# A change to a kernel

A Trainium2 kernel in raw Bass. Each change is traced through the code before it is run; then its result is given, and at the end why.

## The inputs

From the reference program:

~~~python
D_MODEL = 1024
BATCH = 1
SEQ = 256
DEPTH = 1
N_MIXERS = 4
NORM_EPS = 1e-6
GLA_HEADS = 4
GLA_DK = D_MODEL // 2
GLA_DV = D_MODEL
GLA_RANK = 16
GLA_TAU = 16.0
GLA_CHUNK = 64
GLA_IN = 2 * GLA_DK + 2 * GLA_DV + GLA_RANK
RWKV_HEAD = 64
RWKV_HEADS = D_MODEL // RWKV_HEAD
RWKV_DECAY_RANK = 64
RWKV_A_RANK = 64
RWKV_GATE_RANK = 128
RWKV_GN_EPS = 64e-5
RWKV_SHIFT_MIXES = 6
SB_HEADS = 16
SB_HEAD_DIM = D_MODEL // SB_HEADS
SB_BLOCK = 128
ML_HEADS = 4
ML_DK = D_MODEL // 2
ML_DV = D_MODEL
ML_CHUNK = 64
ML_IN = 2 * ML_DK + 2 * ML_DV + 2 * ML_HEADS
FFN_DIM = 2816
CONV_WIDTH = 3
ATT_HEADS = 8
ATT_HEAD_DIM = 128
KV_LATENT = 256
IDX_HEADS = 8
IDX_DIM = 64
TOPK_MAX = 256
Q_BLOCK = 128
ATT_SCALE = ATT_HEAD_DIM ** -0.5
INDEX_SCALE = (IDX_HEADS ** -0.5) * (IDX_DIM ** -0.5)
DN_HEADS = 8
DN_DK = 128
DN_DV = 128
CONV_WIDTH_2 = 4
CHUNK = 64
N_GROUPS = 4
EXPERTS_PER_GROUP = 8
N_EXPERTS = N_GROUPS * EXPERTS_PER_GROUP
EXPERT_TOPK = 2
EXPERT_FF = 512
MOE_BLOCK = 128
def setup_inputs(seed=0):
    out = dict(first_inputs(seed))
    for name, value in second_inputs(seed + 1).items():
        if name != "x":
            out[name + "_2"] = value
    return out
def setup_inputs(seed=0):
    import zlib
    import numpy as np
    out = dict(_drawn_inputs(seed))
    spreads = {}
    factors = {'l0_gla_out_norm': 2.958,
     'l0_norm2': 2.858,
     'l0_ffn_conv_b': 2.822,
     'b_ada_2': 3.515,
     'kv_norm_g_2': 7.494,
     'dn_norm_g_2': 31.643}
    for name, (base, spread) in spreads.items():
        noise = np.random.default_rng([zlib.crc32(name.encode()), seed]).standard_normal(out[name].shape)
        drawn = base * np.exp(spread * noise) if base else spread * noise
        out[name] = jnp.asarray(drawn.astype(out[name].dtype))
    for name, factor in factors.items():
        out[name] = (out[name] * factor).astype(out[name].dtype)
    return out
~~~

## The kernel

This version passes the check below. Parts that the changes do not touch are left out, as marked.

~~~python
from contextlib import ExitStack
import numpy as np
import concourse.bass as bass
from concourse import mybir
F32 = mybir.dt.float32
I32 = mybir.dt.int32
ALU = mybir.AluOpType
ACT = mybir.ActivationFunctionType
AX_X = mybir.AxisListType.X
P = 128
T = 256
NT = T // P
D = 1024
KD = D // P
HALF = 512
# ... lines 16 to 21 left out
FT = FF // P
# ... lines 23 to 30 left out
NH, NDK = 8, 128
# ... lines 32 to 40 left out
def constant_table():
# ... lines 42 to 64 left out
    parts.append(("first", np.broadcast_to(np.arange(8, 0, -1)[None, :], (P, 8))))
    at = 0
    for name, part in parts:
        CONSTS[name] = (at, part.shape[1])
        at += part.shape[1]
    return np.ascontiguousarray(np.concatenate([x[1].astype(np.float32) for x in parts], axis=1))
CONST_TABLE = constant_table()
NCONST = CONST_TABLE.shape[1]
COLS = {}
# ... lines 74 to 78 left out
def build_program(nc, I, out):
    ctx = ExitStack()
    with ctx:
        def sb(name, shape):
            return ctx.enter_context(nc.sbuf_tensor(name, shape, F32))
        S = {}
# ... lines 85 to 88 left out
        main = sb("main", [P, 24 * U])
# ... lines 90 to 92 left out
        ps = ctx.enter_context(nc.psum_tensor("ps", [P, 8, HALF], F32))
        def unit(i, a=0, b=U):
            return main[:, i * U + a:i * U + b]
# ... lines 96 to 107 left out
        def bank(b, n=1):
            return ps[:, b:b + n, :].rearrange("p b c -> p (b c)")
# ... lines 110 to 114 left out
        sem(*[f"ring{i}_loaded" for i in range(RING)], "chunk_done")
        def chunk(n):
            return main[:, (RING0 + 2 * (n % RING)) * U:(RING0 + 2 * (n % RING) + 2) * U]
        def chunk8(n):
            return chunk(n).rearrange("p (k c) -> p k c", k=KD)
        def wide(w, a, n=HALF):
            return w[:, a:a + n].rearrange("(k p) c -> p k c", p=P)
        CHUNKS = []
        def add_chunk(src, k=KD, n=HALF):
            CHUNKS.append((src, k, n))
            return len(CHUNKS) - 1
        w_gla = I["l0_gla_w_in"]
        C_GLA = [add_chunk(wide(w_gla, HALF * i)) for i in range(6)]
        C_GLA_OUT = [add_chunk(wide(I["l0_gla_w_out"], HALF * i)) for i in range(2)]
        N_FIRST = len(CHUNKS)
        w_in = I["w_in_2"].rearrange("b d n -> (b d) n")
        def latent(w):
            return w.rearrange("b h (c p) d -> p (b h c) d", p=P)
        C_CKV = add_chunk(wide(w_in, 1024, LAT), n=LAT)
        C_KW = add_chunk(wide(w_in, 1792, 72), n=72)
        C_QI = add_chunk(wide(w_in, 1280))
        C_QA = [add_chunk(wide(w_in, 0))]
        C_QA.append(add_chunk(wide(w_in, HALF)))
        C_UK = add_chunk(latent(I["w_uk_2"]), k=16, n=P)
# ... lines 139 to 146 stand in the diff
        C_WO = [add_chunk(wide(I["w_out_2"].rearrange("b d n -> (b d) n"), HALF * i)) for i in range(2)]
        N_SECOND = len(CHUNKS)
        def ring_wait(pe, n):
            pe.wait_ge(S[f"ring{n % RING}_loaded"], 16 * (n // RING + 1))
        def load_ring(sp, n):
            if n >= RING:
                sp.wait_ge(S["chunk_done"], n - RING + 1)
            src, k, c = CHUNKS[n]
            dst = chunk(n)[:, 0:k * c].rearrange("p (k c) -> p k c", k=k)
            sp.dma_start(dst, src).then_inc(S[f"ring{n % RING}_loaded"], 16)
# ... lines 157 to 168 left out
        sq = unit(9)
        w_alow = unit(12, 0, KD * GRANK).rearrange("p (k r) -> p k r", k=KD)
        w_aup, b_alpha = main[0:GRANK, 12 * U + 512:12 * U + 1024], main[0:1, 12 * U + 1024:12 * U + 1536]
        alT = main[0:GRANK, 12 * U + 1536:12 * U + 1792]
        ss, rstd = small[:, 0:16], small[:, 16:32]
        up_w = [unit(12 + s).rearrange("p (k g c) -> p k g c", k=KD, g=2) for s in range(2)]
# ... lines 175 to 180 left out
        ada_w = main[:, 10 * U:12 * U].rearrange("p (k c) -> p k c", k=KD)
# ... lines 182 to 184 left out
        h1T = cols8(2)
        qaT, khT, vh, yaT = cols8(3), cols8(4), rows2(5), cols8(6)
# ... lines 187 to 198 left out
        mixed = cols8(1)
# ... lines 200 to 203 left out
        g_in, beta, soft_g = small[:, 160:176], small[:, 176:192], small[:, 192:208]
# ... lines 205 to 207 left out
        rq, rk = cols8(7), cols8(8)
# ... lines 209 to 214 left out
        dstate, vnew = unit(9, 0, 1024).rearrange("p (h c) -> p h c", h=NH), unit(9, 1024).rearrange("p (h c) -> p h c", h=NH)
# ... lines 216 to 221 left out
        eps_col = small[:, 298:299]
        gate_w, up2_w, down2_w = ([unit(12 + 6 * s + 2 * m, 0, 2 * U) for s in range(2)] for m in range(3))
        h2T = cols8(2)
        w_route = unit(3, 0, KD * (NG + NE)).rearrange("p (k c) -> p k c", k=KD)
        xsel = [unit(6, T * i, T * (i + 1)).rearrange("p (k s) -> p k s", k=KD) for i in range(2)]
# ... lines 227 to 238 left out
        gmax, gsum, top1, top2, ratio, gat1, gat2, first = (unit(5, 320 + 2 * i, 322 + 2 * i) for i in range(8))
        spread = unit(5, 384, 448).rearrange("p (j g i) -> p j g i", j=NT, g=NG)
        chosen, gates_e, rank = (unit(5, 448 + 64 * i, 512 + 64 * i) for i in range(3))
        zero_row = main[0:1, 5 * U + 1024:5 * U + 1152]
        ln_g2, ln_b2 = unit(8, 0, 1024), unit(8, 1024)
        gt_row2 = unit(10, 0, 1024)
        STEPS = {}
        for group, steps in (
            ("gate_sums", (("alow_done", 1), ("alpha_done", 1), ("cum_done", 1))),
            ("gla_inputs", (("alow_copied", 1), ("logs_ready", 1), ("end_diff", 1), ("q_ready", 1), ("k_ready", 2))),
# ... lines 249 to 255 stand in the diff
            for step_name, n in steps:
                STEPS[step_name] = (group, before)
                before += n
        def made(step_name):
            return S[STEPS[step_name][0]]
        def after(step_name, n):
            group, before = STEPS[step_name]
            return S[group], before + n
        sem("x_loaded", "consts_loaded", "cols_loaded", "alpha_loaded", "dve_step", "act_step",
            "rows_scaled", "square_summed", "root_taken", "turned", "turned_copied", "norm_var")
# ... lines 266 to 269 left out
        sem("up0_loaded", "up1_loaded", "down0_loaded", "down1_loaded", "up_done", "down_done", "conv_tap",
            "conv_part", "conv_ready", "gate_sig", "hm_ready", "x2_ready", "fnorm_loaded", "x3_ready", "stored")
        sem("ada_loaded", "ada_done", "mod_ready", "cond_ready", "mod_plus", "x_turned", "h1_ready", "ckv_ready", "ckv_turned", "ckvT_ready",
            "kidx_ready", "widx_ready", "qidx_ready", "rel_done", "rel_ready", "rel_used", "qatt_ready", "kh_ready", "vh_ready",
            "conv2_tap", "conv2_ready", "act_silu2", "att_scores", "att_masked", "att_max",
            "att_exp", "att_prob", "att_turned", "att_probT", "att_pv", "ya_ready", "gate_a_ready", "mixed_a_ready")
        sem("rows_small_loaded",
# ... lines 277 to 283 stand in the diff
        block = ctx.enter_context(nc.Block())
        @block.sync
        def _(sp):
            sp.dma_start(x, I["x"].rearrange("b (j p) d -> p (b j) d", p=P)).then_inc(S["x_loaded"], 16)
            sp.dma_start(consts[:], I["consts"]).then_inc(S["consts_loaded"], 16)
            sp.dma_start(cols[:], I["cols"]).then_inc(S["cols_loaded"], 16)
            with nc.allow_non_contiguous_dma(reason="64-byte rows of the low-rank projection"):
# ... lines 291 to 293 left out
            sp.dma_start(dt_row, I["dt_bias_2"].broadcast_to([P, NH])).then_inc(S["rows_small_loaded"], 16)
            sp.dma_start(alog_row, I["a_log_2"].broadcast_to([P, NH])).then_inc(S["rows_small_loaded"], 16)
# ... lines 296 to 329 left out
            sp.wait_ge(S["dn_o"], 4)
            sp.dma_start(ln_g, I["ln_g_2"][:, 0, :].broadcast_to([P, D])).then_inc(S["ln_gb_loaded"], 16)
            sp.dma_start(ln_b, I["ln_b_2"][:, 0, :].broadcast_to([P, D])).then_inc(S["ln_gb_loaded"], 16)
# ... lines 333 to 337 left out
            def load_matrix(e, s, m):
                w, name, k = ((gate_w, "w_gate_2", KD), (up2_w, "w_up_2", KD), (down2_w, "w_down_2", 4))[m]
# ... lines 340 to 343 left out
            sp.wait_ge(S["chunk_done"], N_SECOND - 3)
            load_matrix(1, 1, 1)
            sp.wait_ge(S["chunk_done"], N_SECOND - 2)
            load_matrix(1, 1, 2)
            sp.wait_ge(S["mixed_ready"], 2)
            load_matrix(0, 0, 0)
            sp.wait_ge(S["chunk_done"], N_SECOND - 1)
            load_matrix(0, 0, 2)
            sp.wait_ge(S["chunk_done"], N_SECOND)
            load_matrix(1, 1, 0)
            def load_expert(e, s, done):
                sp.wait_ge(S["expert_done"], done)
# ... lines 356 to 365 left out
        def _(pe):
            def turn_rows(src, banks, done):
                for j in range(NT):
                    for kk in range(2):
                        for q in range(4):
                            m = pe.transpose(ps[:, banks[2 * j + kk], q * P:(q + 1) * P],
                                             src[:, j, (4 * kk + q) * P:(4 * kk + q + 1) * P], ident)
                        m.then_inc(S[done] if done in S else made(done), 1)
            def project_cols(n, banks, lhs=None, first=0, tiles=4, act=None):
                for m4 in range(tiles):
                    for k in range(KD):
                        m = pe.matmul(ps[:, banks[m4 // 2], (m4 % 2) * T:(m4 % 2) * T + T],
                                      chunk8(n)[:, k, m4 * P:(m4 + 1) * P], act[:, k, :], start=(k == 0), stop=(k == KD - 1))
                m.then_inc(S["chunk_done"], 1)
            def project_rows(n, banks, act):
                for j in range(NT):
                    for k in range(KD):
                        m = pe.matmul(ps[:, banks[j], :], act[:, k, j * P:(j + 1) * P], chunk8(n)[:, k, :],
                                      start=(k == 0), stop=(k == KD - 1))
                m.then_inc(S["chunk_done"], 1)
# ... lines 386 to 390 left out
            for k in range(KD):
                m = pe.matmul(ps[0:GRANK, 4, 0:T], w_alow[:, k, :], hT[:, k, :], start=(k == 0), stop=(k == KD - 1))
            m.then_inc(made("alow_done"), 1)
            ring_wait(pe, 0)
            project_cols(0, (0, 1), act=hT)
# ... lines 396 to 400 left out
            ring_wait(pe, 1)
            project_cols(1, (2, 3), act=hT)
# ... lines 403 to 407 left out
            ring_wait(pe, 2)
            project_rows(2, (4, 7), hT)
            ring_wait(pe, 3)
            pe.wait_ge(*after("q_ready", 1))
            project_rows(3, (0, 1), hT)
            ring_wait(pe, 4)
            pe.wait_ge(S["v_copied"], 2)
            project_rows(4, (4, 7), hT)
            ring_wait(pe, 5)
# ... lines 417 to 461 left out
            ring_wait(pe, 6)
            project_rows(6, (2, 4), yT)
            ring_wait(pe, 7)
# ... lines 465 to 471 left out
            def ff_up(i, s, free):
# ... lines 473 to 475 left out
                for g in range(2):
                    for k in range(KD):
                        m = pe.matmul(ps[:, 4 + s, g * T:(g + 1) * T], up_w[s][:, k, g, :], hT[:, k, :],
                                      start=(k == 0), stop=(k == KD - 1))
                m.then_inc(S["up_done"], 1)
            def ff_down(done, loaded, s, last=False):
                pe.wait_ge(S["hm_ready"], done)
# ... lines 483 to 488 left out
            def ada(loaded):
                pe.wait_ge(S["ada_loaded"], loaded)
                for k in range(KD):
                    for q in range(4):
                        m = pe.matmul(ps[q * 32:(q + 1) * 32, 6, 0:P], cond[:, k:k + 1].broadcast_to([P, 32]),
                                      ada_w[:, k, q * P:(q + 1) * P], start=(k == 0), stop=(k == KD - 1))
# ... lines 495 to 516 left out
            def turn_k(src, done):
                for k in range(KD):
                    for j in range(NT):
                        m = pe.transpose(ps[:, 4 + k // 2, (k % 2) * T + j * P:(k % 2) * T + (j + 1) * P], src[:, j, k * P:(k + 1) * P], ident)
                    if k % 2:
                        m.then_inc(S[done] if done in S else made(done), 1)
# ... lines 523 to 527 left out
            ring_wait(pe, C_CKV)
            for j in range(NT):
                for k in range(KD):
                    m = pe.matmul(ps[:, 0, j * LAT:(j + 1) * LAT], h1T[:, k, j * P:(j + 1) * P],
                                  chunk(C_CKV)[:, k * LAT:(k + 1) * LAT], start=(k == 0), stop=(k == KD - 1))
            m.then_inc(S["chunk_done"], 1)
            ring_wait(pe, C_KW)
            kw = chunk(C_KW)[:, 0:KD * 72].rearrange("p (k c) -> p k c", k=KD)
            for k in range(KD):
                pe.matmul(ps[0:IDH, 1, 0:T], kw[:, k, 0:IDH], h1T[:, k, :], start=(k == 0), stop=(k == KD - 1))
            for j in range(NT):
                for k in range(KD):
                    m = pe.matmul(ps[:, 2, j * IH:(j + 1) * IH], h1T[:, k, j * P:(j + 1) * P], kw[:, k, IDH:72],
                                  start=(k == 0), stop=(k == KD - 1))
            m.then_inc(S["chunk_done"], 1)
            ring_wait(pe, C_QI)
            project_cols(C_QI, (4, 5), act=h1T)
# ... lines 545 to 553 left out
            ring_wait(pe, C_QA[0])
            pe.wait_ge(S["widx_ready"], 1)
            project_cols(C_QA[0], (2, 3), act=h1T)
# ... lines 557 to 563 left out
            ring_wait(pe, C_QA[1])
            pe.wait_ge(S["qatt_ready"], 1)
            project_cols(C_QA[1], (2, 3), act=h1T)
            ring_wait(pe, C_UK)
# ... lines 568 to 573 left out
            m.then_inc(S["chunk_done"], 1)
            ring_wait(pe, C_UV)
# ... lines 576 to 579 left out
                    for c in range(2):
                        m = pe.matmul(ps[:, 2 * j + half, :], ckvT[:, c, j * P:(j + 1) * P], uv[:, c, 4 * half:4 * half + 4, :], start=(c == 0), stop=(c == 1))
            m.then_inc(S["chunk_done"], 1)
            pe.wait_ge(S["rel_ready"], 8)
            for i in range(6):
                ring_wait(pe, C_QKVD[i])
                if i >= 2:
# ... lines 587 to 593 stand in the diff
                if n >= 1:
                    pe.wait_ge(S["att_masked"], n)
                for i in range(4):
                    h, w = 4 * g + i, P * (j + 1)
                    m = pe.matmul(ps[:, i // 2, (i % 2) * T:(i % 2) * T + w], qaT[:, h, j * P:(j + 1) * P], khT[:, h, 0:w], start=True, stop=True)
                m.then_inc(S["att_scores"], 1)
            def att_out(n):
                j, g = GROUPS[n]
                pe.wait_ge(S["att_prob"], n + 1)
                if n >= 1:
                    pe.wait_ge(S["att_probT"], n)
                for i in range(4):
                    for s in range(j + 1):
# ... lines 607 to 612 stand in the diff
                    h = 4 * g + i
                    for s in range(j + 1):
                        m = pe.matmul(ps[:, 2 + n % 2, i * P:(i + 1) * P], vh[:, s, h * P:(h + 1) * P], probT[n % 2][:, i, s, :],
# ... lines 616 to 641 stand in the diff
                    pe.wait_ge(*after("ab_y", 1))
# ... lines 643 to 654 stand in the diff
                                  g_in[:, j * 8 + h:j * 8 + h + 1].broadcast_to([P, P]), const("upto"), start=True, stop=True)
            m.then_inc(made("GB_done"), 1)
            pe.wait_ge(*after("gcols_ready", 1))
            for h in range(NH):
                for j in range(NT):
                    m = pe.matmul(ps[:, h // 2, (h % 2) * T + j * P:(h % 2) * T + (j + 1) * P],
                                  beta[:, j * 8 + h:j * 8 + h + 1].broadcast_to([P, P]), ident, start=True, stop=True)
# ... lines 662 to 669 left out
            pe.wait_ge(*after("eGB_ready", 1))
# ... lines 671 to 674 left out
            for j in range(NT):
                for h in range(NH):
# ... lines 677 to 679 left out
            for j in range(NT):
                for h in range(NH):
# ... lines 682 to 684 left out
            for i in range(2):
                ring_wait(pe, C_Z[i])
                project_rows(C_Z[i], (4 + i, 6 + i), h1T)
# ... lines 688 to 711 left out
            def dn_heads(f):
                for h in range(NH):
                    m = f(h)
                return m
            for j in range(NT):
# ... lines 717 to 720 left out
                for half in range(2):
                    c, r = 2 * j + half, half * CH
                    ob = 2 if j == 0 else 6
                    def part(b0, h):
                        return ps[r:r + CH, b0 + h // 4, (h % 4) * P:(h % 4 + 1) * P]
# ... lines 726 to 739 left out
                    dn_heads(lambda h: pe.matmul(part(ob, h), qkT[r:r + CH, 2 * h + j, r:r + CH], vnew[r:r + CH, h, :],
                                                 start=(c == 0 and h % 4 == 0), stop=True, skip_group_check=True)).then_inc(S["dn_o"], 1)
            for i, banks in enumerate(((0, 1), (4, 5))):
                ring_wait(pe, C_GD[i])
                project_cols(C_GD[i], banks, act=h1T)
# ... lines 745 to 748 left out
            for i, banks in enumerate(((2, 3), (6, 7))):
                ring_wait(pe, C_BRD[i])
                project_cols(C_BRD[i], banks, act=ydT)
            pe.wait_ge(S["mixed_ready"], 1)
            for k in range(KD):
                m = pe.matmul(ps[:, 2 + k // 4, (k % 4) * P:(k % 4 + 1) * P], mod[:, 16 + k:17 + k].broadcast_to([P, P]), ident, start=True, stop=True)
            m.then_inc(S["gt_done"], 1)
            pe.wait_ge(S["mixed_ready"], 2)
            for i, banks in enumerate(((0, 4), (1, 5))):
                ring_wait(pe, C_WO[i])
                project_rows(C_WO[i], banks, mixed)
            pe.wait_ge(S["x4_ready"], 2)
# ... lines 761 to 766 left out
            for j in range(NT):
                for k in range(KD):
                    m = pe.matmul(ps[:, 4, j * 36:(j + 1) * 36], h2T[:, k, j * P:(j + 1) * P], w_route[:, k, :], start=(k == 0), stop=(k == KD - 1))
# ... lines 770 to 795 left out
            def turn_selection(src, selected):
                pe.wait_ge(S["selg_ready"], selected)
                for j in range(NT):
                    m = pe.transpose(ps[:, 6, j * P:(j + 1) * P], src[:, j, :], ident)
# ... lines 800 to 810 left out
            def gate_up(s, n):
                pe.wait_ge(S["xs_ready"], n)
                for k in range(KD):
                    for q in range(4):
                        w = (gate_w, up2_w)[q // 2][s].rearrange("p (k c) -> p k c", k=KD)[:, k, (q % 2) * T:(q % 2 + 1) * T]
                        m = pe.matmul(ps[q * SLOTS:(q + 1) * SLOTS, 5, 0:T], xsel[s][:, k, :], w, start=(k == 0), stop=(k == KD - 1))
# ... lines 817 to 871 left out
                pe_expert(NE - 4 + g, g, (NE // 4 - 1) * 96 + (g // 2 + 1) * 48, ahead=(g < 3))
            turn_selection(selg4, pe.snap(blocks) + 2)
            place(y4, pe.snap(blocks))
            pe.drain().then_inc(S["experts_summed"], 1)
            for k in range(KD):
                m = pe.matmul(ps[:, 4 + k // 4, (k % 4) * P:(k % 4 + 1) * P], mod[:, 40 + k:41 + k].broadcast_to([P, P]), ident, start=True, stop=True)
            m.then_inc(S["gt_done"], 1)
# ... lines 879 to 887 stand in the diff
            def norm_root(r, srcs, n):
                add_squares(srcs)
                take_root(r, n)
            def centred_root(n):
                for j in range(NT):
                    act.wait_ge(S["ln_in"], NT * n + j + 1)
                    act.activation(lnt[:, j, :], x[:, j, :], ACT.Copy, accum_out=lsum[:, j:j + 1]).then_inc(S["ln_sum"], 1)
                for j in range(NT):
                    act.wait_ge(S["ln_mean"], NT * n + j + 1)
                    act.activation(lnt[:, j, :], x[:, j, :], ACT.Square, bias=lsum[:, j:j + 1], accum_out=ss[:, j:j + 1]).then_inc(S["square_summed"], 1)
                take_root(6 + n, NT)
# ... lines 899 to 902 left out
            act.activation(soft, z, ACT.Abs).then_inc(S["act_step"], 1)
            act.wait_ge(S["act_step"], 1)
            act.activation(soft, soft, ACT.Exp, scale=-1.0).then_inc(S["act_step"], 1)
            act.wait_ge(S["act_step"], 2)
            act.activation(soft, soft, ACT.Ln, bias=1.0).then_inc(made("alpha_soft"), 1)
# ... lines 908 to 915 left out
            for half, banks in ((0, (4, 7)), (1, (0, 1))):
                act.wait_ge(S["chunk_done"], 3 + half)
                for j in range(NT):
                    act.activation(v_rows[:, j, half * HALF:(half + 1) * HALF], bank(banks[j]), ACT.Copy).then_inc(S["v_copied"], 1)
            for half, banks in ((0, (4, 7)), (1, (2, 3))):
                act.wait_ge(S["chunk_done"], 5 + half)
# ... lines 922 to 933 left out
            def ff_taps(done, s, i):
                act.wait_ge(S["up_done"], done + 1)
                for g in range(2):
                    act.activation(conv[s][:, g, :], ps[:, 4 + s, g * T:(g + 1) * T], ACT.Identity,
                                   scale=cols[:, bass.ds(COLS["conv_w"][0] + 2 * 2 * FT + g * FT + i, 1)],
                                   bias=cols[:, bass.ds(COLS["conv_b"][0] + g * FT + i, 1)]).then_inc(S["conv_tap"], 1)
                act.wait_ge(S["conv_ready"], done + 1)
# ... lines 941 to 950 left out
            for k in range(4):
                act.wait_ge(S["x_turned"], k // 2 + 1)
                act.activation(h1T[:, k, :], ps[:, 4 + k // 2, (k % 2) * T:(k % 2 + 1) * T], ACT.Identity, scale=mod[:, 8 + k:9 + k], bias=mod[:, k:k + 1]).then_inc(S["h1_ready"], 1)
            act.wait_ge(S["chunk_done"], C_CKV + 1)
            norm_root(4, [ps[:, 0, j * LAT:(j + 1) * LAT] for j in range(NT)], NT)
            act.wait_ge(S["chunk_done"], C_KW + 1)
            act.activation(kiT[IDH:P, :], ps[0:IDH, 1, 0:T], ACT.Copy).then_inc(S["kidx_ready"], 1)
            act.wait_ge(S["chunk_done"], C_QI + 1)
            act.activation(qiT.rearrange("p k t -> p (k t)"), bank(4, 2), ACT.Copy).then_inc(S["qidx_ready"], 1)
            for j in range(NT):
# ... lines 961 to 967 left out
                act.wait_ge(S["chunk_done"], C_QA[j] + 1)
                act.activation(qaT[:, 4 * j:4 * j + 4, :].rearrange("p k t -> p (k t)"), bank(2, 2), ACT.Copy).then_inc(S["qatt_ready"], 1)
            act.wait_ge(S["chunk_done"], C_UK + 1)
            for i in range(2):
                act.activation(khT[:, 4 * i:4 * i + 4, :].rearrange("p k t -> p (k t)"), bank(2 * i, 2), ACT.Copy).then_inc(S["kh_ready"], 1)
            act.wait_ge(S["chunk_done"], C_UV + 1)
            for j in range(NT):
                act.activation(vh[:, j, :], bank(2 * j, 2), ACT.Copy).then_inc(S["vh_ready"], 2)
            for n in range(24):
                act.wait_ge(S["chunk_done"], C_QKVD[n // 4] + 1)
                b = 4 + (n // 4) % 2 * 2 + (n % 4) // 2
                act.activation(dnT[:, n, :], ps[:, b, (n % 2) * T:(n % 2 + 1) * T], ACT.Copy,
                               scale=col("dn_conv")[:, 3 * 24 + n:3 * 24 + n + 1]).then_inc(S["conv2_tap"], 1)
# ... lines 981 to 986 stand in the diff
                for i in range(4):
# ... lines 988 to 1001 stand in the diff
            act.activation(rk, kT, ACT.Square).then_inc(made("l2_sq"), 1)
            act.wait_ge(S["chunk_done"], C_AB + 1)
            ab = ps[:, 0, 0:32].rearrange("p (j c) -> p j c", j=NT)
            act.activation(beta.rearrange("p (j c) -> p j c", j=NT), ab[:, :, 8:16], ACT.Sigmoid).then_inc(made("beta_ready"), 1)
            act.wait_ge(*after("ab_y", 1))
            act.activation(soft_g, g_in, ACT.Abs).then_inc(made("ab_abs"), 1)
# ... lines 1008 to 1020 stand in the diff
            act.wait_ge(*after("tail_diff", 1))
            act.activation(tail, tail, ACT.Exp).then_inc(made("G_exp"), 1)
            act.wait_ge(*after("dec_ready", 1))
            act.activation(decay, decay, ACT.Exp).then_inc(made("dec_exp"), 1)
            act.activation(eGB.rearrange("p n c -> p (n c)"), bank(4, 4), ACT.Exp).then_inc(made("eGB_ready"), 1)
            for i in range(2):
                act.wait_ge(S["chunk_done"], C_Z[i] + 1)
                act.wait_ge(*after("qkT_ready", 1))
                for j in range(NT):
                    act.activation(z_rows[:, j, i * HALF:(i + 1) * HALF], bank(4 + i + 2 * j), ACT.Silu).then_inc(S["z_ready"], 1)
            act.wait_ge(*after("X_turned", 1))
            for g in range(4):
                act.activation(X[:, 4 * g:4 * g + 4, :].rearrange("p n c -> p (n c)"), bank(4 + g), ACT.Copy).then_inc(S["X_ready"], 1)
            for n in range(16):
                act.wait_ge(S["X_done"], n + 1)
                g = n % 4
# ... lines 1037 to 1049 stand in the diff
            act.wait_ge(S["x4_ready"], 2)
            for k in range(4):
                act.wait_ge(S["h2_turned"], k // 2 + 1)
                act.activation(h2T[:, k, :], ps[:, 4 + k // 2, (k % 2) * T:(k % 2 + 1) * T], ACT.Identity, scale=mod[:, 32 + k:33 + k],
                               bias=mod[:, 24 + k:25 + k]).then_inc(S["h2_ready"], 1)
            act.wait_ge(S["logits_ready"], 1)
            act.activation(grp[:, :, 4:8], grp[:, :, 0:4], ACT.Exp).then_inc(S["group_exp"], 1)
# ... lines 1057 to 1105 left out
            act.wait_ge(S["gt_done"], 2)
            act.activation(gt_row2, bank(4, 2), ACT.Copy).then_inc(S["gt_ready"], 1)
            centred_root(1)
        @block.vector
        def _(dve):
# ... lines 1111 to 1116 left out
            def norm_scale(r, sums, n, width, eps=RMS_EPS):
                dve.wait_ge(S["square_summed"], sums)
                dve.tensor_scalar(rstd[:, 0:n], ss[:, 0:n], 1.0 / width, eps, ALU.mult, ALU.add).then_inc(S["norm_var"], 1)
# ... lines 1120 to 1124 left out
            def copy_turned(dst, banks, gain, turned, first, done):
                for j in range(NT):
                    for kk in range(2):
                        dve.wait_ge(S[turned], first + 2 * j + kk + 1)
                        dve.tensor_tensor(dst[:, 4 * kk:4 * kk + 4, j * P:(j + 1) * P],
                                          bank(banks[2 * j + kk]).rearrange("p (k t) -> p k t", k=4),
                                          gain[:, 4 * kk:4 * kk + 4].unsqueeze(2).broadcast_to([P, 4, P]), ALU.mult).then_inc(S[done] if done in S else made(done), 1)
# ... lines 1132 to 1174 left out
            for half, banks in ((0, (2, 4)), (1, (3, 7))):
                dve.wait_ge(S["chunk_done"], 7 + half)
# ... lines 1177 to 1183 left out
            def ff_conv(done, s, i, taps):
# ... lines 1185 to 1195 left out
            def ff_mul(done, s, free):
                dve.wait_ge(S["gate_sig"], done + 1)
# ... lines 1198 to 1200 left out
            def take_ada(done):
                dve.wait_ge(S["ada_done"], done)
                dve.tensor_copy(ada_rows, ps[:, 6, 0:P]).then_inc(S["ada_rows_ready"], 1)
            def modulation(i, done):
                dve.wait_ge(S["ada_turned"], done)
# ... lines 1206 to 1232 left out
            for k in range(4, KD):
                dve.wait_ge(S["x_turned"], k // 2 + 1)
                dve.tensor_scalar(h1T[:, k, :], ps[:, 4 + k // 2, (k % 2) * T:(k % 2 + 1) * T], mod[:, 8 + k:9 + k], mod[:, k:k + 1], ALU.mult, ALU.add).then_inc(S["h1_ready"], 1)
# ... lines 1236 to 1240 left out
            dve.wait_ge(S["chunk_done"], C_KW + 1)
# ... lines 1242 to 1271 left out
            for n in range(24):
# ... lines 1273 to 1280 left out
                m.then_inc(S["conv2_ready"], 1)
            for n in range(4):
# ... lines 1283 to 1286 left out
                dve.tensor_tensor(prob[n % 2][:, :, 0:w], bank(0, 2).rearrange("p (h s) -> p h s", h=4)[:, :, 0:w],
                                  keep[:, j, 0:w].unsqueeze(1).broadcast_to([P, 4, w]), ALU.add).then_inc(S["att_masked"], 1)
                dve.wait_ge(S["att_masked"], n + 1)
                step(dve.reduce_max(amax[:, 4 * n:4 * n + 4], prob[n % 2][:, :, 0:w], AX_X))
                dve.tensor_scalar(amax[:, 4 * n:4 * n + 4], amax[:, 4 * n:4 * n + 4], -ATT_SCALE, None, ALU.mult).then_inc(S["att_max"], 1)
                dve.wait_ge(S["att_exp"], 4 * n + 4)
                step(dve.reciprocal(asum[:, 4 * n:4 * n + 4], asum[:, 4 * n:4 * n + 4]))
# ... lines 1294 to 1306 stand in the diff
            per_head = lambda row: row.unsqueeze(1).broadcast_to([P, NT, NH])
            gj = g_in.rearrange("p (j c) -> p j c", j=NT)
            dve.tensor_tensor(gj, ab[:, :, 0:8], per_head(dt_row), ALU.add).then_inc(made("ab_y"), 1)
            dve.wait_ge(*after("ab_y", 1))
            dve.wait_ge(*after("ab_soft", 1))
            dve.wait_ge(*after("ea_ready", 1))
            step(dve.scalar_tensor_tensor(out=g_in, in0=g_in, scalar=0.0, in1=soft_g, op0=ALU.max, op1=ALU.add))
            dve.scalar_tensor_tensor(out=gj, in0=gj, scalar=-1.0, in1=per_head(ea_row), op0=ALU.mult, op1=ALU.mult).then_inc(made("g_ready"), 1)
# ... lines 1315 to 1320 stand in the diff
            dve.tensor_tensor(tail, G_end, G_col, ALU.subtract).then_inc(made("tail_diff"), 1)
            dve.wait_ge(*after("GB_done", 1))
            for n in range(16):
                h, j = n // 2, n % 2
                m = dve.tensor_scalar(decay[:, n, :], ps[:, 4 + n // 4, (n % 4) * P:(n % 4 + 1) * P], G_col[:, j * 8 + h:j * 8 + h + 1], 0.0,
                                      ALU.subtract, ALU.min)
            m.then_inc(made("dec_ready"), 1)
            dve.wait_ge(*after("G_exp", 2))
            step(dve.tensor_tensor(beG, beta, eG, ALU.mult))
            dve.wait_ge(*after("dec_exp", 1))
# ... lines 1331 to 1340 left out
            def rows_times(dst, b0, scal, done):
                for j in range(NT):
                    m = dve.tensor_tensor(dst[:, j, :].rearrange("p (h c) -> p h c", h=NH), bank(b0 + 2 * j, 2).rearrange("p (h c) -> p h c", h=NH),
                                          scal[:, j * 8:(j + 1) * 8].unsqueeze(2).broadcast_to([P, NH, P]), ALU.mult)
                m.then_inc(S[done] if done in S else made(done), 1)
# ... lines 1346 to 1362 left out
            for j in range(NT):
                for half in range(2):
# ... lines 1365 to 1374 left out
                        dve.tensor_copy(dstate.rearrange("p h c -> p (h c)"), bank(4, 2)).then_inc(S["dstate_ready"], 1)
                    else:
                        dve.wait_ge(S["dn_inter"], c)
                        dve.wait_ge(S["dstate_ready"], c)
                        for h in range(NH):
# ... lines 1380 to 1383 left out
            norm_scale(5, 4 * NT + NT * GH + NT * NH, NT * NH, P)
            for j in range(NT):
                for h in range(NH):
# ... lines 1387 to 1391 left out
            for i, b0 in enumerate((2, 6)):
                dve.wait_ge(S["chunk_done"], C_BRD[i] + 1)
# ... lines 1394 to 1396 left out
                step(dve.tensor_tensor(gate_d[:, part, :].rearrange(flat), bank(b0, 2), gate_d[:, part, :].rearrange(flat), ALU.mult))
                dve.tensor_tensor(mixed[:, part, :].rearrange(flat), mixed[:, part, :].rearrange(flat), gate_d[:, part, :].rearrange(flat),
                                  ALU.add).then_inc(S["mixed_ready"], 1)
            def layer_norm(n, banks, waits, gate, sums, params, gain, shift, done):
                for j in range(NT):
# ... lines 1402 to 1405 left out
                    dve.scalar_tensor_tensor(out=x[:, j, :], in0=x[:, j, :], scalar=ALPHA, in1=lnt[:, j, :], op0=ALU.mult, op1=ALU.add).then_inc(S["ln_in"], 1)
                for j in range(NT):
                    dve.wait_ge(S["ln_sum"], NT * n + j + 1)
                    dve.tensor_scalar(lsum[:, j:j + 1], lsum[:, j:j + 1], -1.0 / D, None, ALU.mult).then_inc(S["ln_mean"], 1)
                dve.wait_ge(S["ln_mean"], NT * n + NT)
# ... lines 1411 to 1414 left out
                for j in range(NT):
                    dve.scalar_tensor_tensor(out=x[:, j, :], in0=centred[:, j, :], scalar=rstd[:, j:j + 1], in1=shift, op0=ALU.mult, op1=ALU.add).then_inc(S[done], 1)
            dve.wait_ge(S["gt_ready"], 1)
            SUMS5 = 4 * NT + NT * GH + NT * NH
            layer_norm(0, {(0, 0): 0, (1, 0): 4, (0, 1): 1, (1, 1): 5},
                       [(S["chunk_done"], C_WO[0] + 1), (S["chunk_done"], C_WO[1] + 1)], gt_row, SUMS5 + NT,
                       (S["ln_gb_loaded"], 32), ln_g, ln_b, "x4_ready")
            for k in range(4, KD):
# ... lines 1423 to 1432 left out
            def earliest_max(values, n, top, onehot):
                step(dve.reduce_max(top, values, AX_X))
                step(dve.tensor_tensor(cand[:, :, 0:n], values, wide8(top, n), ALU.is_equal))
                step(dve.tensor_tensor(cand[:, :, 0:n], cand[:, :, 0:n], const("first")[:, 0:n].unsqueeze(1).broadcast_to([P, NT, n]), ALU.mult))
                step(dve.reduce_max(first, cand[:, :, 0:n], AX_X))
                step(dve.tensor_tensor(onehot, cand[:, :, 0:n], wide8(first, n), ALU.is_equal))
# ... lines 1439 to 1460 left out
            for src, dst in ((both8, chosen), (gate8, gates_e)):
                for j in range(NT):
                    m = dve.tensor_tensor(dst[:, j * NE:(j + 1) * NE].rearrange("p (g i) -> p g i", g=NG), src[:, j].unsqueeze(1).broadcast_to([P, NG, EPG]),
# ... lines 1464 to 1540 left out
            dve.wait_ge(S["gt_ready"], 2)
            dve.wait_ge(S["experts_summed"], 1)
            layer_norm(1, {(0, 0): 0, (0, 1): 1, (1, 0): 2, (1, 1): 3}, [(S["gt_ready"], 2), (S["gt_ready"], 2)], gt_row2, SUMS5 + 2 * NT,
                       (S["ln_gb2_loaded"], 32), ln_g2, ln_b2, "x5_ready")
        @block.gpsimd
        def _(pool):
            pool.memset(eps_col, 1e-6).then_inc(S["eps_ready"], 1)
# ... lines 1548 to 1559 left out
            pool.wait_ge(*after("eGB_ready", 1))
# ... lines 1561 to 1579 left out
def kernel(**inputs):
# ... lines 1581 to 1584 left out
    I = {n: nc.dram_tensor(f"in_{n}", a.shape, F32, kind="ExternalInput").ap() for n, a in arrays.items()}
# ... lines 1586 to 1589 left out
~~~

## The check

Each version is built for the chip and then run in the instruction-level simulator with its race detector on. The run must end, and the outputs must be finite and agree with the reference within bounds. A version can fail by a data race, a semaphore race, a deadlock, NaN or inf, wrong values, a read of memory that it has not written, or a refusal by the build. The simulator fills memory that was never written with NaN and refuses most reads of bytes that still belong to an earlier tile.

## Change 1, to the kernel above

~~~diff
--- before.py
+++ after.py
@@ -139,8 +139,8 @@
         C_UV = add_chunk(latent(I["w_uv_2"]), k=16, n=P)
         C_QKVD = [add_chunk(wide(w_in, 1864 + HALF * i)) for i in range(6)]
         C_GA = [add_chunk(wide(w_in, 5976 + HALF * i)) for i in range(2)]
+        C_AB = add_chunk(wide(w_in, 4936, 16), n=16)
         C_BRA = [add_chunk(wide(I["w_br_att_2"].rearrange("b d n -> (b d) n"), HALF * i)) for i in range(2)]
-        C_AB = add_chunk(wide(w_in, 4936, 16), n=16)
         C_Z = [add_chunk(wide(w_in, 4952 + HALF * i)) for i in range(2)]
         C_GD = [add_chunk(wide(w_in, 7000 + HALF * i)) for i in range(2)]
         C_BRD = [add_chunk(wide(I["w_br_dn_2"].rearrange("b d n -> (b d) n"), HALF * i)) for i in range(2)]
@@ -249,7 +249,7 @@
             ("gla_decays", (("alpha_soft", 1), ("cum_ready", 1), ("decays_ready", 2), ("end_decay", 1))),
             ("delta_sums", (("l2_sum", 2), ("gcols_done", 1), ("GB_done", 1), ("bB_done", 1), ("kk_done", 1), ("kq_done", 1), ("k_turned", 1), ("v_turned", 1), ("X_turned", 1), ("w_done", 1))),
             ("delta_ready", (("ab_y", 1), ("g_ready", 1), ("qk_norm", 2), ("gcols_ready", 1), ("tail_diff", 1), ("dec_ready", 1), ("dbeta_ready", 1), ("AT_ready", 1), ("qkT_ready", 1), ("k_rows_ready", 2), ("v_rows_ready", 1))),
-            ("delta_decays", (("l2_sq", 2), ("beta_ready", 1), ("ab_abs", 2), ("ab_soft", 1), ("ea_ready", 1), ("l2_root", 2), ("G_exp", 2), ("dec_exp", 1), ("eGB_ready", 1))),
+            ("delta_decays", (("l2_sq", 2), ("beta_ready", 1), ("ab_abs", 2), ("ea_ready", 1), ("ab_soft", 1), ("l2_root", 2), ("G_exp", 2), ("dec_exp", 1), ("eGB_ready", 1))),
         ):
             sem(group)
             before = 0
@@ -277,7 +277,7 @@
             "qd2_ready", "z_ready",
             "level_masked", "XT_ready", "X_ready", "T1_done", "N1_ready", "X_done", "XT_done", "nw_ready", "u_done",
             "ws_done", "vnew_ready", "dn_inter", "dn_upd", "dstate_ready", "dn_o", "gate_d_ready", "yd_ready", "yd_turned", "ydT_ready",
-            "mixed_ready", "gt_done", "gt_ready", "ln_in", "ln_sum", "ln_mean", "ln_gb_loaded", "x4_ready", "eps_ready")
+            "mixed_ready", "gt_done", "gt_ready", "ln_in", "ln_sum", "ln_mean", "ln_gb_loaded", "x4_ready", "eps_ready", "l2_log")
         sem("route_loaded", "h2_turned", "h2_ready", "logits_done", "logits_ready", "group_exp", "ratio_exp", "ratio_in", "chosen_ready", "ranks_done",
             "tables_ready", "zero_ready", "experts_a_loaded", "experts_b_loaded", "expert_done", "sel_ready", "xs_done", "xs_ready",
             "gate_up_done", "gate_act", "h_ready", "h_turned", "hT_ready", "down2_done", "yexp_ready", "placed", "selg_turned", "selgT_ready", "xs_scaled", "experts_summed", "x5_ready", "ln_gb2_loaded", "xrows_ready", "xs_turned", "selg_ready", "ada_rows_ready", "ada_turned")
@@ -587,7 +587,6 @@
                     pe.wait_ge(S["conv2_ready"], 4 * (i - 1))
                 project_cols(C_QKVD[i], (4, 5) if i % 2 == 0 else (6, 7), act=h1T)
             pe.wait_ge(S["vh_ready"], 4)
-            pe.wait_ge(S["conv2_ready"], 24)
             GROUPS = [(j, g) for j in range(NT) for g in range(2)]
             def att_scores(n):
                 j, g = GROUPS[n]
@@ -607,6 +606,8 @@
                         m = pe.transpose(ps[:, 4 + i // 2, ((i % 2) * 2 + s) * P:((i % 2) * 2 + s + 1) * P], prob[n % 2][:, i, s * P:(s + 1) * P], ident)
                 m.then_inc(S["att_turned"], 1)
                 pe.wait_ge(S["att_probT"], n + 1)
+                if n == 0:
+                    pe.wait_ge(S["gate_a_ready"], 1)
                 if n >= 2:
                     pe.wait_ge(S["ya_ready"], n - 1)
                 for i in range(4):
@@ -616,26 +617,28 @@
                                       start=(s == 0), stop=(s == j))
                 m.then_inc(S["att_pv"], 1)
             att_scores(0)
+            ring_wait(pe, C_GA[0])
+            project_cols(C_GA[0], (2, 3), act=h1T)
+            pe.wait_ge(S["conv2_ready"], 24)
+            ring_wait(pe, C_GA[1])
             for n in range(4):
                 if n + 1 < 4:
                     att_scores(n + 1)
+                for k in range(KD):
+                    m = pe.matmul(ps[:, 6 + n // 2, (n % 2) * T:(n % 2 + 1) * T], chunk8(C_GA[1])[:, k, n * P:(n + 1) * P], h1T[:, k, :],
+                                  start=(k == 0), stop=(k == KD - 1))
+                if n == 3:
+                    m.then_inc(S["chunk_done"], 1)
                 att_out(n)
-            pe.wait_ge(S["att_masked"], 4)
-            pe.wait_ge(S["ya_ready"], 4)
-            for i in range(2):
-                ring_wait(pe, C_GA[i])
-                project_cols(C_GA[i], (2 * i, 2 * i + 1), act=h1T)
-            for i in range(2):
-                ring_wait(pe, C_BRA[i])
-                project_cols(C_BRA[i], (4 + 2 * i, 5 + 2 * i), act=yaT)
             ring_wait(pe, C_AB)
             ab = chunk(C_AB)[:, 0:KD * 16].rearrange("p (k c) -> p k c", k=KD)
-            pe.wait_ge(S["gate_a_ready"], 2)
+            pe.wait_ge(S["att_masked"], 4)
             for j in range(NT):
                 for k in range(KD):
                     m = pe.matmul(ps[:, 0, j * 16:(j + 1) * 16], h1T[:, k, j * P:(j + 1) * P], ab[:, k, :], start=(k == 0), stop=(k == KD - 1))
             m.then_inc(S["chunk_done"], 1)
-            pe.wait_ge(S["mixed_a_ready"], 2)
+            pe.wait_ge(S["gate_a_ready"], 2)
+            pe.wait_ge(S["ya_ready"], 4)
             for i, (r, b0) in enumerate(((rq, 4), (rk, 0))):
                 pe.wait_ge(*after("l2_sq", i + 1))
                 if i == 1:
@@ -643,12 +646,17 @@
                 for b in range(4):
                     m = pe.matmul(bank(b0 + b), const("ones"), r[:, 2 * b:2 * b + 2, :], start=True, stop=True)
                 m.then_inc(made("l2_sum"), 1)
+            pe.wait_ge(S["l2_log"], 1)
+            for i in range(2):
+                ring_wait(pe, C_BRA[i])
+                project_cols(C_BRA[i], (4 + 2 * i, 5 + 2 * i), act=yaT)
             pe.wait_ge(*after("g_ready", 1))
-            pe.wait_ge(*after("l2_root", 2))
+            pe.wait_ge(S["l2_log"], 2)
             for j in range(NT):
                 pe.matmul(ps[:, 0, j * 8:(j + 1) * 8], const("upto"), g_in[:, j * 8:(j + 1) * 8], start=True, stop=True)
                 m = pe.matmul(ps[:, 0, 16 + j * 8:24 + j * 8], const("chunk"), g_in[:, j * 8:(j + 1) * 8], start=True, stop=True)
             m.then_inc(made("gcols_done"), 1)
+            pe.wait_ge(S["mixed_a_ready"], 2)
             for h in range(NH):
                 for j in range(NT):
                     m = pe.matmul(ps[:, 4 + h // 2, (h % 2) * T + j * P:(h % 2) * T + (j + 1) * P],
@@ -879,9 +887,9 @@
         @block.scalar
         def _(act):
             steps = [0]
-            def add_squares(srcs, first=0):
+            def add_squares(srcs, first=0, squares=sq):
                 for i, src in enumerate(srcs, first):
-                    act.activation(sq[:, i * src.shape[-1]:(i + 1) * src.shape[-1]], src, ACT.Square, accum_out=ss[:, i:i + 1]).then_inc(S["square_summed"], 1)
+                    act.activation(squares[:, i * src.shape[-1]:(i + 1) * src.shape[-1]], src, ACT.Square, accum_out=ss[:, i:i + 1]).then_inc(S["square_summed"], 1)
             def take_root(r, n):
                 act.wait_ge(S["norm_var"], r + 1)
                 act.activation(rstd[:, 0:n], rstd[:, 0:n], ACT.Sqrt).then_inc(S["root_taken"], 1)
@@ -981,6 +989,9 @@
             for i in range(3):
                 act.wait_ge(S["conv2_ready"], 8 * (i + 1))
                 act.activation(dnT[:, 8 * i:8 * i + 8, :], dnT[:, 8 * i:8 * i + 8, :], ACT.Silu).then_inc(S["act_silu2"], 1)
+            def gate_a(i, b0):
+                act.wait_ge(S["chunk_done"], C_GA[i] + 1)
+                act.activation(mixed[:, 4 * i:4 * i + 4, :].rearrange("p k t -> p (k t)"), bank(b0, 2), ACT.Sigmoid).then_inc(S["gate_a_ready"], 1)
             for n in range(4):
                 j = n // 2
                 act.wait_ge(S["att_max"], n + 1)
@@ -988,14 +999,14 @@
                     w = P * (j + 1)
                     act.activation(prob[n % 2][:, i, 0:w], prob[n % 2][:, i, 0:w], ACT.Exp, scale=ATT_SCALE, bias=amax[:, 4 * n + i:4 * n + i + 1],
                                    accum_out=asum[:, 4 * n + i:4 * n + i + 1]).then_inc(S["att_exp"], 1)
+                if n == 0:
+                    gate_a(0, 2)
                 act.wait_ge(S["att_turned"], n + 1)
                 if n >= 2:
                     act.wait_ge(S["att_pv"], n - 1)
                 act.activation(probT[n % 2][:, :, 0:j + 1, :].rearrange("p h s q -> p h (s q)"),
                                bank(4, 2).rearrange("p (h c) -> p h c", h=4)[:, :, 0:P * (j + 1)], ACT.Copy).then_inc(S["att_probT"], 1)
-            for i in range(2):
-                act.wait_ge(S["chunk_done"], C_GA[i] + 1)
-                act.activation(mixed[:, 4 * i:4 * i + 4, :].rearrange("p k t -> p (k t)"), bank(2 * i, 2), ACT.Sigmoid).then_inc(S["gate_a_ready"], 1)
+            gate_a(1, 6)
             act.wait_ge(S["att_pv"], 4)
             act.wait_ge(S["eps_ready"], 1)
             act.activation(rq, qT, ACT.Square).then_inc(made("l2_sq"), 1)
@@ -1008,13 +1019,14 @@
             act.wait_ge(*after("ab_abs", 1))
             act.activation(soft_g, soft_g, ACT.Exp, scale=-1.0).then_inc(made("ab_abs"), 1)
             act.wait_ge(*after("ab_abs", 2))
-            act.activation(soft_g, soft_g, ACT.Ln, bias=1.0).then_inc(made("ab_soft"), 1)
             act.wait_ge(S["rows_small_loaded"], 32)
             act.activation(ea_row, alog_row, ACT.Exp).then_inc(made("ea_ready"), 1)
+            act.activation(soft_g, soft_g, ACT.Ln, bias=1.0).then_inc(made("ab_soft"), 1)
             for i, (r, b0) in enumerate(((rq, 4), (rk, 0))):
                 act.wait_ge(*after("l2_sum", i + 1))
-                act.activation(r.rearrange("p k t -> p (k t)"), bank(b0, 4), ACT.Ln, bias=eps_col).then_inc(S["act_step"], 1)
-                act.wait_ge(S["act_step"], 3 + i)
+                act.activation(r.rearrange("p k t -> p (k t)"), bank(b0, 4), ACT.Ln, bias=eps_col).then_inc(S["l2_log"], 1)
+            for i, r in enumerate((rq, rk)):
+                act.wait_ge(S["l2_log"], i + 1)
                 act.activation(r, r, ACT.Exp, scale=-0.5).then_inc(made("l2_root"), 1)
             act.wait_ge(*after("gcols_ready", 1))
             act.activation(eG, G_col, ACT.Exp).then_inc(made("G_exp"), 1)
@@ -1037,13 +1049,13 @@
                 act.activation(X[:, 4 * g:4 * g + 4, :].rearrange("p n c -> p (n c)"), bank(4 + g), ACT.Copy).then_inc(S["X_ready"], 1)
             act.wait_ge(*after("w_done", 1))
             act.activation(nwT.rearrange("p n c -> p (n c)"), bank(4, 4), ACT.Copy, scale=-1.0).then_inc(S["nw_ready"], 1)
+            for j in range(NT):
+                act.wait_ge(S["dn_o"], 2 * j + 2)
+                add_squares([ps[:, (2 if j == 0 else 6) + h // 4, (h % 4) * P:(h % 4 + 1) * P] for h in range(NH)], j * NH, unit(12))
+            take_root(5, NT * NH)
             for i, b0 in enumerate((0, 4)):
                 act.wait_ge(S["chunk_done"], C_GD[i] + 1)
                 act.activation(gate_d[:, 4 * i:4 * i + 4, :].rearrange("p k t -> p (k t)"), bank(b0, 2), ACT.Sigmoid).then_inc(S["gate_d_ready"], 1)
-            for j in range(NT):
-                act.wait_ge(S["dn_o"], 2 * j + 2)
-                add_squares([ps[:, (2 if j == 0 else 6) + h // 4, (h % 4) * P:(h % 4 + 1) * P] for h in range(NH)], j * NH)
-            take_root(5, NT * NH)
             act.wait_ge(S["gt_done"], 1)
             act.activation(gt_row, bank(2, 2), ACT.Copy).then_inc(S["gt_ready"], 1)
             centred_root(0)
@@ -1294,13 +1306,11 @@
                 for i in range(4):
                     m = dve.tensor_scalar(prob[n % 2][:, i, 0:w], prob[n % 2][:, i, 0:w], asum[:, 4 * n + i:4 * n + i + 1], None, ALU.mult)
                 m.then_inc(S["att_prob"], 1)
-                dve.wait_ge(S["att_pv"], n + 1)
-                dve.tensor_copy(yaT[:, 4 * (n % 2):4 * (n % 2) + 4, j * P:(j + 1) * P], bank(2 + n % 2).rearrange("p (h q) -> p h q", h=4)).then_inc(S["ya_ready"], 1)
-            for i in range(2):
-                dve.wait_ge(S["chunk_done"], C_BRA[i] + 1)
-                dve.wait_ge(S["gate_a_ready"], i + 1)
-                m4 = mixed[:, 4 * i:4 * i + 4, :].rearrange("p k t -> p (k t)")
-                dve.tensor_tensor(m4, m4, bank(4 + 2 * i, 2), ALU.mult).then_inc(S["mixed_a_ready"], 1)
+                for done in ((n - 1,) if n < 3 else (2, 3)):
+                    if done >= 0:
+                        dve.wait_ge(S["att_pv"], done + 1)
+                        dve.tensor_copy(yaT[:, 4 * (done % 2):4 * (done % 2) + 4, done // 2 * P:(done // 2 + 1) * P],
+                                        bank(2 + done % 2).rearrange("p (h q) -> p h q", h=4)).then_inc(S["ya_ready"], 1)
             dve.wait_ge(*after("beta_ready", 1))
             dve.wait_ge(S["rows_small_loaded"], 32)
             ab = ps[:, 0, 0:32].rearrange("p (j c) -> p j c", j=NT)
@@ -1315,6 +1325,11 @@
             for i, (r, t, s) in enumerate(((rq, qT, NDK ** -0.5), (rk, kT, 1.0))):
                 dve.wait_ge(*after("l2_root", i + 1))
                 dve.scalar_tensor_tensor(out=t, in0=t, scalar=s, in1=r, op0=ALU.mult, op1=ALU.mult).then_inc(made("qk_norm"), 1)
+            for i in range(2):
+                dve.wait_ge(S["chunk_done"], C_BRA[i] + 1)
+                dve.wait_ge(S["gate_a_ready"], i + 1)
+                m4 = mixed[:, 4 * i:4 * i + 4, :].rearrange("p k t -> p (k t)")
+                dve.tensor_tensor(m4, m4, bank(4 + 2 * i, 2), ALU.mult).then_inc(S["mixed_a_ready"], 1)
             dve.wait_ge(*after("gcols_done", 1))
             dve.tensor_copy(small[:, 208:240], ps[:, 0, 0:32]).then_inc(made("gcols_ready"), 1)
             dve.wait_ge(*after("gcols_ready", 1))
~~~

### Trace

1. Hunks in diff order.
 - `C_AB` moves ahead of `C_BRA` in the ring list.
 - `delta_decays` swaps `ea_ready` and `ab_soft`; a new semaphore `l2_log` appears.
 - PE: the `conv2_ready` 24 wait moves after `att_scores(0)` and GA[0] (banks 2,3); GA[1] is split over four trips into banks 6,7; `gate_a_ready` 1 gates the first PV.
 - PE: AB (bank 0), then the l2 sums, then BRA (banks 4-7), then gcols (bank 0), then `mixed_a_ready` 2.
 - ACT: `add_squares` takes a buffer; `gate_a(0,2)` runs inside trip 0, `gate_a(1,6)` after the loop; `ea_row` precedes the softplus Ln; both l2 Ln precede both Exp; head squares go to `unit(12)` and precede the `gate_d` sigmoids.
 - DVE: `yaT` copies are delayed one trip; the `mixed` multiply moves after `qk_norm`.

2. Chunk numbers. GLA is 0-5, GLA_OUT 6,7, CKV 8, KW 9, QI 10, QA 11,12, UK 13, UV 14, QKVD 15-20, GA 21,22, AB 23, BRA 24,25, Z 26,27, GD 28,29, BRD 30,31, WO 32,33. PE now consumes 21, 22, 23, 24, 25, each with one `chunk_done`; GA[1] increments only at `if n == 3`. Counts 22, 23, 24, 25, 26 agree with every `C_x + 1` wait. The tail loads (`N_SECOND - 3` frees main units 20,21; `N_SECOND - 1` frees 16,17) imply four slots from unit 16. BRA[0] is chunk 24 and its load waits for `chunk_done` 21, reached by QKVD. No cycle there.

3. Can `att_scores(0)` write banks 0,1 early? `pe.wait_ge(S["vh_ready"], 4)` stands before it, so ACT has read banks 0-3 for `vh`. Conv uses only 4-7. GA[0] in banks 2,3 is covered by the same wait. Before anything touches banks 4-7, `conv2_ready` 24 is waited. These close.

4. GA[1] pieces: trip 0 writes bank 6 columns 0:256, trip 1 bank 6 256:512, trips 2 and 3 bank 7. By the Trainium skill's PSUM page, trip 1's `start` clears the bits of the whole bank, but not its data. Trip 0's group has ended, so its sums stay. Nobody reads 6,7 until `gate_a(1, 6)` waits `chunk_done` 23. Transposes in `att_out` use 4,5. Different banks, no collision.

5. Attention loop by hand.
 - Trip 0: DVE masks scores 0, ACT exps, then `gate_a(0, 2)` waits `chunk_done` 22, which PE reached before its loop. PE transposes after `att_prob` 1; ACT copies on `att_turned` 1; PE waits `gate_a_ready` 1 and writes bank 2. ACT does gate_a before `att_turned`, and PE needs neither for GA[0], so no cycle.
 - Trip 1: DVE does trip 1's softmax, then waits `att_pv` 1 and copies bank 2, `ya_ready` 1. PE writes bank 3 meanwhile; its sigmoid reader ended under `gate_a_ready` 1.
 - Trip 2: PE waits `ya_ready` 1 before bank 2. DVE copies PV 1 after `att_pv` 2.
 - Trip 3: PE waits `ya_ready` 2 before bank 3. DVE copies 2 and 3 on `att_pv` 3 and 4. Final count 4.
 The destinations `4 * (done % 2)` and `done // 2 * P` match the old mapping.

6. Is `prob[0]` overwritten in DVE trip 2 before PE transposed it? DVE waited `att_pv` 1 in trip 1, and PV 0 needs `att_probT` 1, which needs `att_turned` 1. For `prob[1]` in trip 3, trip 2's `att_pv` 2 serves. `probT` keeps its `att_pv` n-1 wait. Closed.

7. After the loop. AB in bank 0 waits `att_masked` 4, the last DVE read of 0,1. The rq sum writes 4-7: 4,5 were read by `att_probT` 4 (waited inside `att_out(3)`), 6,7 by `gate_a_ready` 2. The rk sum writes 0-3: `after("ab_y", 1)` is waited, and DVE issues ab_y after `beta_ready`, so both readers of bank 0 are finished; `ya_ready` 4 frees 2,3.

8. `delta_decays` counts: l2_sq 1,2; beta 3; ab_abs 4,5; ea_ready 6; ab_soft 7; l2_root 8,9. ACT issues exactly that sequence. The softplus Ln still follows the wait for `ab_abs` 2. `delta_ready` remains ab_y 1, g_ready 2, qk_norm 3,4, then gcols_ready; the moved mixed multiply uses its own semaphore.

9. BRA writes banks 4-7 after `l2_log` 1, the rq Ln that read them. Gcols writes bank 0 after `l2_log` 2. GB writes 4-7 after `mixed_a_ready` 2. Cycle check: mixed needs qk_norm, which needs both roots, which need `l2_log` 2 and `l2_sum` 2; PE issues both sums before BRA. `g_ready` needs ab_soft, already issued before the Ln pair. DVE runs mixed before it waits `gcols_done`; PE issues gcols before it waits `mixed_a_ready`. No cycle.
 The in-place Exp waits `l2_log` i+1 from the Ln. The dropped `act_step` values 3 and 4 have no other printed waiter.

10. `yaT` is now read later by BRA. Could a later tensor overwrite unit 6 first? The printed decay, eGB and row writers follow `gcols_ready`, which DVE issues after both mixed multiplies, hence after `chunk_done` 26. Closed for printed writers.

11. `mixed` is now written during attention. It is `cols8(1)`; qaT, khT, vh, yaT and h1T are units 3,4,5,6,2. Where `prob`, `probT`, `keep` lie is left out, so whether any shares unit 1 cannot be read; rq's wait for `att_pv` 4 fits prob and probT in units 7,8, but does not prove it.

12. Head squares. `sq` is unit 9, holding `dstate` and `vnew`, still live when `dn_o` is only 2. The new buffer avoids that. Columns run 0 to 16*128 = 2048, which fits a unit. Sources for j=0 are banks 2,3; PE's `ob` in the second half is 6, dstate uses 4,5. For j=1 `dn_o` 4 is waited. Is unit 12 free? It is below the ring at 16, and its next load, `load_matrix(0, 0, 0)`, waits `mixed_ready` 2, so some tensor in units 12,13 lives until then. If that is `gate_d`, it is now written after `take_root`, whose `norm_var` wait follows all `square_summed`, so the order is safe. Its layout is in left-out lines.

13. Moving `gate_d` after the root: ACT waits `norm_var`, DVE supplies it after its delta loop, which needs no later ACT work. PE's GD projection needs no later ACT result. Previously the root implied banks 0,1,4,5 had been read; now `yd_ready` does not. The yd transposes are in left-out lines and their banks are unknown. BRD uses 2,3,6,7; WO in 0,4,1,5 waits `mixed_ready` 2, which needs gate_d. Printed uses are ordered.

14. Weighing: all printed semaphores, banks and counts close. The riskiest new access is the squares write into `unit(12)` during the delta loop; its ordering with the next load closes through `mixed_ready` 2, though its tenant is unseen. The early `mixed` write and the yd transpose banks are lesser doubts. No fault is shown, so the forecast is a pass, with a data race as the leading alternative.

Verdict before the run: it passes the check (chance of passing: 77 in 100).

### Result

The version passed the check.

## Why change 1 passed

A near version failed with a data race:

~~~text
RaceCondition: Single-core race (core 0)
WRITE(main) without proper synchronization with prior op WRITE(main) which is DVE instruction #451, but this WRITE is only synchronized with DVE instructions through #450.
Prior Instruction I-6959 : DVE TensorScalarPtr wait:S[dstate_ready]>=1 out=[dt.float32@main_set+18432:[[49152, 128], [1, 128]]] in=[dt.float32@main_set+18432:[[49152, 128], [1, 128]], dt.float32@main_set+6271:[[49152, 128], [1, 1]], dt.float32@ps_set+2048:[[4096, 128], [1, 128]]] op0=AluOpType.mult reverse0=False op1=AluOpType.add reverse1=False apply_transpose=False is_tensor_scalar_addr=False is_scalar_tensor_tensor=True is_tensor_tensor_scan=False negate_second_output=False 
[cut]
~~~

From that version to this one:

~~~diff
--- before.py
+++ after.py
@@ -888,7 +888,7 @@
         def _(act):
             steps = [0]
-            def add_squares(srcs, first=0):
+            def add_squares(srcs, first=0, squares=sq):
                 for i, src in enumerate(srcs, first):
-                    act.activation(sq[:, i * src.shape[-1]:(i + 1) * src.shape[-1]], src, ACT.Square, accum_out=ss[:, i:i + 1]).then_inc(S["square_summed"], 1)
+                    act.activation(squares[:, i * src.shape[-1]:(i + 1) * src.shape[-1]], src, ACT.Square, accum_out=ss[:, i:i + 1]).then_inc(S["square_summed"], 1)
             def take_root(r, n):
                 act.wait_ge(S["norm_var"], r + 1)
@@ -1052,5 +1052,5 @@
             for j in range(NT):
                 act.wait_ge(S["dn_o"], 2 * j + 2)
-                add_squares([ps[:, (2 if j == 0 else 6) + h // 4, (h % 4) * P:(h % 4 + 1) * P] for h in range(NH)], j * NH)
+                add_squares([ps[:, (2 if j == 0 else 6) + h // 4, (h % 4) * P:(h % 4 + 1) * P] for h in range(NH)], j * NH, unit(12))
             take_root(5, NT * NH)
             for i, b0 in enumerate((0, 4)):
~~~

The place most likely to break is the reordering that puts the head squares ahead of the `gate_d` sigmoids. ACT now writes the squares after only `act.wait_ge(S["dn_o"], 2 * j + 2)`, so for j = 0 this is inside DVE's delta loop.

`sq = unit(9)` is the storage of `dstate` and `vnew`. The near version wrote there. The message names DVE I-6959, writing main+18432 = 9 × 2048 in place with bank 4 (ps+2048) as an input and waiting `dstate_ready` 1: the in-place `dstate` update of the second chunk. The other WRITE is covered through DVE #450 but not #451. Its instruction is cut off; it is very likely ACT's square output, since the output buffer is the only thing the two versions differ in.

Passing `unit(12)` through the new `squares` argument moves those 16 × 128 = 2048 columns away from the live state. Its next printed load, `load_matrix(0, 0, 0)`, waits `mixed_ready` 2, which follows the root through `gate_d`.

Before the change, `sq` was protected because the squares followed the wait on `C_GD[i] + 1`, a projection PE issues after its delta loop; the last `dstate` ordering there is in left-out lines.

The deciding rule, from the message: overlapping writes by two engines need synchronization that covers the earlier one.

On a chip. No chip run of this version is shown, and a pass in the simulator leaves that open.

The trace in hindsight. The forecast was right. Step 12 decided it: "`sq` is unit 9, holding `dstate` and `vnew`, still live when `dn_o` is only 2" is the near version's race, and `unit(12)` is what avoids it. The chunk numbers 21 to 25, the `ya_ready` count of 4, the `delta_decays` order and the 2048 columns recount correctly. Steps 11 and 13 rested on left-out lines (where `prob` and `probT` lie, the yd transpose banks), and step 12 guessed at the tenant of units 12 and 13. The pass settles these doubts for the simulator only.

To carry over. When an instruction that writes throwaway output is moved earlier, check what else lives in its scratch buffer at the new time; the wait that orders its input need not protect its output.
